# A change to a kernel

A Trainium2 kernel in Tile. Each change is traced through the code before it is run; then its result is given, and at the end why.

## The inputs

From the reference program:

~~~python
D_MODEL = 1024
BATCH = 1
SEQ = 512
DEPTH = 2
DEC_BATCH = 1
DEC_SEQ = 256
PAST_LEN = 128
ATT_HEADS = 4
ATT_QK_DIM = 64
ATT_V_DIM = 128
ATT_WIDTH = ATT_HEADS * ATT_V_DIM
LSTM_HEADS = 4
LSTM_QK_DIM = 64
LSTM_V_DIM = 128
LSTM_WIDTH = LSTM_HEADS * LSTM_V_DIM
MIX_WIDTH = ATT_WIDTH + LSTM_WIDTH
N_GATES = 4 * LSTM_HEADS
COL_WIDTHS = (ATT_HEADS * 2 * ATT_QK_DIM,
              ATT_HEADS * 2 * ATT_QK_DIM,
              ATT_WIDTH,
              LSTM_HEADS * LSTM_QK_DIM,
              LSTM_HEADS * LSTM_QK_DIM,
              LSTM_WIDTH,
              LSTM_WIDTH,
              N_GATES)
IN_WIDTH = 512 + 512 + 512 + 256 + 256 + 512 + 512 + 16
V_COLS = ((1024, 1536), (2048, 2560))
D_FF = 2816
CONV_WIDTH = 3
Q_BLOCK = 128
CHUNK = 128
ALPHA = (2 * DEPTH) ** 0.25
BETA = (8 * DEPTH) ** -0.25
EPS = 1e-5
kernel_name = "hybrid_diffattn_mlstm_encoder"
_drawn_inputs = setup_inputs
def setup_inputs(seed: int = 0) -> dict:
    key = jax.random.key(seed)
    ks = jax.random.split(key, 20)
    f32 = jnp.float32
    nrm = lambda k, shape: jax.random.normal(k, shape, f32)
    col = jnp.arange(IN_WIDTH)
    v_mask = ((col >= V_COLS[0][0]) & (col < V_COLS[0][1])) | ((col >= V_COLS[1][0]) & (col < V_COLS[1][1]))
    col_scale = jnp.where(v_mask, BETA, 1.0).astype(f32)
    w_in = nrm(ks[2], (DEPTH, D_MODEL, IN_WIDTH)) * (D_MODEL ** -0.5) * col_scale
    f_off = jnp.linspace(3.0, 6.0, LSTM_HEADS, dtype=f32)
    zero_h = jnp.zeros((LSTM_HEADS,), f32)
    gate_off = jnp.concatenate([zero_h, f_off, zero_h, f_off])
    gate_bias = gate_off + 0.1 * nrm(ks[3], (DEPTH, N_GATES))
    return {
        "x_prompt": nrm(ks[0], (BATCH, SEQ, D_MODEL)),
        "x_sample": nrm(ks[1], (DEC_BATCH, DEC_SEQ, D_MODEL)),
        "w_in": w_in,
        "gate_bias": gate_bias,
        "lam_q1": 0.1 * nrm(ks[4], (DEPTH, ATT_QK_DIM)),
        "lam_k1": 0.1 * nrm(ks[5], (DEPTH, ATT_QK_DIM)),
        "lam_q2": 0.1 * nrm(ks[6], (DEPTH, ATT_QK_DIM)),
        "lam_k2": 0.1 * nrm(ks[7], (DEPTH, ATT_QK_DIM)),
        "att_norm_g": 1.0 + 0.02 * nrm(ks[8], (DEPTH, ATT_WIDTH)),
        "lstm_norm_g": 1.0 + 0.02 * nrm(ks[9], (DEPTH, LSTM_WIDTH)),
        "w_out": nrm(ks[10], (DEPTH, MIX_WIDTH, D_MODEL)) * (MIX_WIDTH ** -0.5) * BETA,
        "ln1_g": 1.0 + 0.02 * nrm(ks[11], (DEPTH, D_MODEL)),
        "ln1_b": 0.02 * nrm(ks[12], (DEPTH, D_MODEL)),
        "w_gu": nrm(ks[13], (DEPTH, D_MODEL, 2 * D_FF)) * (D_MODEL ** -0.5) * BETA,
        "conv_w": nrm(ks[14], (DEPTH, CONV_WIDTH, D_FF)) * (CONV_WIDTH ** -0.5),
        "conv_b": 0.02 * nrm(ks[15], (DEPTH, D_FF)),
        "w_down": nrm(ks[16], (DEPTH, D_FF, D_MODEL)) * (D_FF ** -0.5) * BETA,
        "ln2_g": 1.0 + 0.02 * nrm(ks[17], (DEPTH, D_MODEL)),
        "ln2_b": 0.02 * nrm(ks[18], (DEPTH, D_MODEL)),
    }
def setup_inputs(seed=0):
    import zlib
    import numpy as np
    out = dict(_drawn_inputs(seed))
    spreads = {}
    factors = {'lam_q1': 4.501,
     'lam_q2': 2.992,
     'lam_k2': 2.793,
     'att_norm_g': 8.0,
     'lstm_norm_g': 8.0,
     'conv_b': 8.0}
    for name, (base, spread) in spreads.items():
        noise = np.random.default_rng([zlib.crc32(name.encode()), seed]).standard_normal(out[name].shape)
        drawn = base * np.exp(spread * noise) if base else spread * noise
        out[name] = __import__('jax').numpy.asarray(drawn.astype(out[name].dtype))
    for name, factor in factors.items():
        out[name] = (out[name] * factor).astype(out[name].dtype)
    return out
~~~

## The kernel

This version passes the check below.

~~~python
import math
from contextlib import ExitStack
import numpy as np
import concourse.bacc as bacc
import concourse.bass as bass
import concourse.tile as tile
from concourse import mybir
from concourse.bass_utils import run_bass_kernel_spmd
from concourse.masks import make_identity
F32 = mybir.dt.float32
F32R = mybir.dt.float32r
AF = mybir.ActivationFunctionType
ALU = mybir.AluOpType
PSUM = bass.MemoryType.PSUM
DEPTH = 2
SA, SB = 512, 256
T = SA + SB
NT = T // 128
D = 1024
DFF = 2816
NFF = DFF // 128
ALPHA = (2 * DEPTH) ** 0.25
EPS = 1e-5
BIG = 1e30
SEQS = ((0, 2), (2, 6))
FF_GROUPS = ((0, 6), (6, 12), (12, 18), (18, 22))
RING = 8
NPAIR = 6
NRAW = 3
WCOL = 1056
LAG = 2
class Weights:
    def __init__(self, nc, raw_pool, hl_pool, items):
        self.nc, self.raw_pool, self.hl_pool, self.items = nc, raw_pool, hl_pool, items
        self.raw, self.hl = {}, {}
        self.n_dma = self.n_conv = self.n_got = self.n_done = 0
    def _dma(self, i):
        ap, n, _ = self.items[i]
        t = self.raw_pool.tile([128, WCOL], F32, tag="raw", name=f"raw{i}")
        self.nc.sync.dma_start(t[:, :n], ap)
        self.raw[i] = t
    def _conv(self, i):
        _, n, dst = self.items[i]
        while self.n_dma <= i:
            self._dma(self.n_dma)
            self.n_dma += 1
        r = self.raw.pop(i)
        if dst is None:
            h = self.hl_pool.tile([128, WCOL], F32R, tag="wh", name=f"wh{i}")[:, :n]
            l = self.hl_pool.tile([128, WCOL], F32R, tag="wl", name=f"wl{i}")[:, :n]
            src = r[:, :n]
            self.hl[i] = (h, l)
        else:
            h, l = dst
            src = r[:, :n].rearrange("p (k t) -> p k t", k=8)
        self.nc.scalar.activation(h, src, AF.Identity)
        self.nc.vector.tensor_tensor(out=l, in0=src, in1=h.bitcast(F32), op=ALU.subtract)
        while self.n_dma < min(len(self.items), i + 1 + NRAW):
            self._dma(self.n_dma)
            self.n_dma += 1
    def pump(self):
        live = sum(1 for j in range(self.n_done, self.n_conv) if self.items[j][2] is None)
        while self.n_conv < len(self.items):
            if self.items[self.n_conv][2] is None:
                if live >= NPAIR:
                    break
                live += 1
            self._conv(self.n_conv)
            self.n_conv += 1
    def get(self, a):
        while self.items[self.n_got][2] is not None:
            self.n_got += 1
        i = self.n_got
        self.n_got += 1
        h, l = self.hl[i]
        return i, h.rearrange("p (a b) -> p a b", a=a), l.rearrange("p (a b) -> p a b", a=a)
    def done(self, i):
        self.hl.pop(i)
        self.n_done = i + 1
        self.pump()
def trunk(ctx, nc, tc, d, o, depth=DEPTH):
    V, S, G, PE = nc.vector, nc.scalar, nc.gpsimd, nc.tensor
    X = mybir.AxisListType.X
    cp = ctx.enter_context(tc.tile_pool(name="const", bufs=1))
    wr = ctx.enter_context(tc.tile_pool(name="wraw", bufs=NRAW))
    wh = ctx.enter_context(tc.tile_pool(name="whl", bufs=NPAIR))
    sm = ctx.enter_context(tc.tile_pool(name="small", bufs=4))
    pp = ctx.enter_context(tc.tile_pool(name="psum", bufs=1, space=PSUM))
    banks = {"d": 3, "s": 2, "t": 1, "u": 1, "L": 1}
    def P(tag, name):
        return pp.tile([128, 512], F32, tag=tag, name=name, bufs=banks[tag])
    actA = cp.tile([128, 8, 2, T], F32R, name="actA")
    items = []
    def unit(ap, n=1024):
        items.append((ap, n, None))
    for t in range(NT):
        tok = slice(t * 128, (t + 1) * 128)
        items.append((d["xT"][t], 1024, (actA[:, :, 0, tok], actA[:, :, 1, tok])))
        if t == 0:
            for u in range(4):
                unit(d["w_c1"][0, u], 1056)
    for l in range(depth):
        if l:
            for u in range(4):
                unit(d["w_c1"][l, u], 1056)
        for u in range(4):
            unit(d["w_av"][l, u])
        for h in range(4):
            unit(d["w_aq"][l, h])
            unit(d["w_ak"][l, h])
            if h == 0:
                for u in range(4):
                    unit(d["w_lv"][l, u])
        for u in range(4):
            unit(d["w_lo"][l, u])
        for hf in range(2):
            for u in range(4):
                unit(d["w_out"][l, hf, u])
        seq = []
        for gi, (f0, f1) in enumerate(FF_GROUPS):
            for f in range(f0, f1):
                seq.append(("f", f))
                if f == f0 and gi:
                    seq.append(("g", gi - 1))
        seq.append(("g", len(FF_GROUPS) - 1))
        for kind, i in seq:
            if kind == "f":
                unit(d["w_g"][l, i])
                unit(d["w_u"][l, i])
            else:
                f0, f1 = FF_GROUPS[i]
                for hf in range(2):
                    for u in range(f0 // 2, f1 // 2):
                        unit(d["w_down"][l, hf, u])
    ffn_seq = seq
    W = Weights(nc, wr, wh, items)
    W.pump()
    ident = cp.tile([128, 128], F32, name="ident")
    make_identity(nc, ident)
    dneg = cp.tile([128, 896], F32, name="dneg")
    G.iota(dneg, [[-1, 896]], base=384, channel_multiplier=1, allow_small_or_imprecise_dtypes=True)
    V.scalar_tensor_tensor(out=dneg, in0=dneg, scalar=-1.0, in1=dneg, op0=ALU.mult, op1=ALU.min)
    tri = cp.tile([128, 2, 128], F32, name="tri")
    G.memset(tri, 0.0)
    for di, sg in ((0, 1), (1, -1)):
        G.affine_select(out=tri[:, di, :], in_=tri[:, di, :], pattern=[[sg, 128]], compare_op=ALU.is_ge, fill=BIG, base=0, channel_multiplier=-sg)
    rmask = cp.tile([128, 384], F32, name="rmask")
    G.memset(rmask, 1.0)
    G.memset(rmask[:, ::128], 0.0)
    sel = cp.tile([64, 4, 128], F32, name="sel")
    G.memset(sel, 0.0)
    for di in range(2):
        for pr in range(2):
            for hh in range(2):
                s = sel[:, di * 2 + pr, hh * 64:(hh + 1) * 64]
                G.affine_select(out=s, in_=s, pattern=[[0, 64]], compare_op=ALU.not_equal, fill=1.0, base=-(di * 32 + pr * 2 + hh), channel_multiplier=1)
    mhalf = cp.tile([128, 8], F32, name="mhalf")
    G.memset(mhalf, -0.5)
    gbias = cp.tile([128, DEPTH, 16], F32, name="gbias")
    nc.sync.dma_start(gbias, d["gate_bias"].partition_broadcast(128))
    attg = cp.tile([128, DEPTH, 4], F32, name="attg")
    nc.sync.dma_start(attg, d["attg"])
    convw = cp.tile([128, DEPTH, NFF, 4], F32, name="convw")
    nc.sync.dma_start(convw, d["conv"])
    nlam = cp.tile([128, DEPTH], F32, name="nlam")
    again = cp.tile([128, DEPTH, 4], F32, name="again")
    with tc.tile_pool(name="lam", bufs=1, reuse_waits="tile") as lm:
        lamv = lm.tile([128, DEPTH, 4, 64], F32, name="lamv")
        nc.sync.dma_start(lamv, d["lam"].partition_broadcast(128))
        lprod = lm.tile([128, DEPTH, 2, 64], F32, name="lprod")
        V.tensor_tensor(out=lprod, in0=lamv[:, :, 0::2, :], in1=lamv[:, :, 1::2, :], op=ALU.mult)
        lsum = sm.tile([128, DEPTH, 2], F32, tag="lsum", name="lsum", bufs=1)
        V.reduce_sum(lsum, lprod, axis=X)
    S.activation(lsum, lsum, AF.Exp)
    V.tensor_tensor(out=nlam, in0=lsum[:, :, 1], in1=lsum[:, :, 0], op=ALU.subtract)
    for l in range(DEPTH):
        li = 0.8 - 0.6 * math.exp(-0.3 * l)
        V.tensor_scalar(nlam[:, l:l + 1], nlam[:, l:l + 1], -li, 1.0, op0=ALU.add, op1=ALU.mult)
        V.tensor_scalar(again[:, l, :], attg[:, l, :], 1.0 - li, 0.0, op0=ALU.mult, op1=ALU.add)
    def xh(k, t, p):
        return actA[:, k, p, t * 128:(t + 1) * 128]
    PASSES = ((0, 0), (0, 1), (1, 0))
    def tok_major(t, units, ps, cols):
        n = 0
        for u, (_, h, l) in enumerate(units):
            for kk in range(2):
                for a, b in PASSES:
                    PE.matmul(ps, xh(u * 2 + kk, t, a), (h, l)[b][:, kk, cols], start=n == 0, stop=n == 23)
                    n += 1
    def feat_major(unit_, psA, psB):
        _, h, l = unit_
        n = 0
        for k in range(8):
            for a, b in ((0, 0), (0, 1), (1, 0)):
                w = (h, l)[a][:, k, :]
                PE.matmul(psB, w, actA[:, k, b, 0:SB], start=n == 0, stop=n == 23)
                PE.matmul(psA, w, actA[:, k, b, SB:T], start=n == 0, stop=n == 23)
                n += 1
    def transposed_split(src, name, tag, hi, lo):
        ps = P(tag, name)
        for i in range(4):
            PE.transpose(ps[:, i * 128:(i + 1) * 128], src[:, i * 128:(i + 1) * 128], ident)
        pv = ps.rearrange("p (a b) -> p a b", a=4)
        S.activation(hi, pv, AF.Identity)
        V.tensor_tensor(out=lo, in0=pv, in1=hi.bitcast(F32), op=ALU.subtract)
    for l in range(depth):
        RA = ExitStack()
        ra = RA.enter_context(tc.tile_pool(name=f"ra{l}", bufs=1, reuse_waits="tile", side="right"))
        hq = ra.tile([128, NT, 512], F32, name="hq")
        av = ra.tile([128, NT, 512], F32, name="av")
        sQ = ra.tile([128, 2, T], F32R, name="sQ")
        sK = ra.tile([128, 2, T], F32R, name="sK")
        kL = ra.tile([128, T], F32R, name="kL")
        LP = ExitStack()
        lp = LP.enter_context(tc.tile_pool(name=f"lp{l}", bufs=1, reuse_waits="tile"))
        vaug = lp.tile([128, NT, 4, 129], F32, name="vaug")
        gt = lp.tile([128, NT, 2, 2, 4], F32, name="gt")
        cols = lp.tile([128, NT, 4, 8], F32, name="cols")
        aB = lp.tile([128, 2, 2, 6], F32, name="aB")
        ssq = lp.tile([128, NT, 4], F32, name="ssq")
        rsl = lp.tile([128, NT, 4], F32, name="rsl")
        cst = {}
        lstmg = lp.tile([128, 512], F32, name="lstmg")
        nc.sync.dma_start(lstmg, d["lstmg"][l].partition_broadcast(128))
        def dense(tag, evac):
            units = [W.get(2) for _ in range(4)]
            for t in range(NT):
                p = P("d", f"{tag}{t}")
                tok_major(t, units, p, slice(0, 512))
                evac(t, p)
                yield
            for u in units:
                W.done(u[0])
        def ev_av(t, p):
            S.copy(av[:, t, :], p)
        def ev_lv(t, p):
            if t == 0:
                G.memset(vaug[:, :, :, 128:129], 1.0)
            V.tensor_copy(vaug[:, t, :, 0:128], p.rearrange("p (h v) -> p h v", h=4))
        def lstm_in():
            units = [W.get(2) for _ in range(4)]
            for t in range(NT):
                p1, p2 = P("d", f"c1a{t}"), P("d", f"c1b{t}")
                tok_major(t, units, p1[:, :272], slice(0, 272))
                tok_major(t, units, p2[:, :256], slice(272, 528))
                S.copy(hq[:, t, 0:256], p1[:, 0:256])
                V.tensor_tensor(out=gt[:, t].rearrange("p a b c -> p (a b c)"), in0=p1[:, 256:272], in1=gbias[:, l, :], op=ALU.add)
                S.activation(hq[:, t, 256:512], p2[:, :256], AF.Identity, scale=0.125)
                yield
            for u in units:
                W.done(u[0])
        def gates():
            GP = ExitStack()
            gp = GP.enter_context(tc.tile_pool(name=f"gp{l}", bufs=1, reuse_waits="tile"))
            f = gt[:, :, :, 1, :]
            g1 = gp.tile([128, NT, 2, 4], F32, name="g1")
            g2 = gp.tile([128, NT, 2, 4], F32, name="g2")
            g3 = gp.tile([128, NT, 2, 4], F32, name="g3")
            V.tensor_scalar(g1, f, 0.0, 1.0, op0=ALU.min, op1=ALU.mult)
            V.tensor_scalar(g2, f, 0.0, 1.0, op0=ALU.max, op1=ALU.mult)
            V.tensor_tensor(out=g1, in0=g1, in1=g2, op=ALU.subtract)
            S.activation(g1, g1, AF.Exp)
            V.tensor_scalar(g2, g1, 1.0, 1.0, op0=ALU.add, op1=ALU.mult)
            S.activation(g3, g2, AF.Ln)
            gs = gp.tile([128, NT, 2, 2, 32], F32, name="gs")
            G.memset(gs, 0.0)
            V.tensor_copy(gs[:, :, 0, :, 0:4], gt[:, :, :, 0, :])
            V.scalar_tensor_tensor(out=g1.rearrange("p a b c -> p (a b c)"), in0=g2.rearrange("p a b c -> p (a b c)"), scalar=-1.0,
                                   in1=g1.rearrange("p a b c -> p (a b c)"), op0=ALU.add, op1=ALU.subtract)
            V.reciprocal(g2, g2)
            V.tensor_tensor(out=g1, in0=g1, in1=g2, op=ALU.mult)
            V.tensor_tensor(out=g3, in0=g3, in1=g1, op=ALU.subtract)
            V.tensor_scalar(g1, f, 0.0, 1.0, op0=ALU.min, op1=ALU.mult)
            V.tensor_tensor(out=gs[:, :, 1, :, 0:4], in0=g1, in1=g3, op=ALU.subtract)
            ig = gp.tile([64, T], F32, name="ig")
            lf = gp.tile([64, T], F32, name="lf")
            mo = gp.tile([64, T], F32, name="mo")
            bc = gp.tile([64, T], F32, name="bc")
            t1 = gp.tile([128, T], F32, name="t1")
            t2 = gp.tile([128, T], F32, name="t2")
            mpe = gp.tile([64, 2, 6], F32, name="mpe")
            ae = gp.tile([64, 6], F32, name="ae")
            for c0, c1 in ((0, 4), (4, 6)):
                ps = P("t", f"gT{c0}")
                n = (c1 - c0) * 128
                for t in range(c0, c1):
                    PE.transpose(ps[:, (t - c0) * 128:(t - c0 + 1) * 128], gs[:, t].rearrange("p a b c -> p (a b c)"), ident)
                S.copy(ig[:, c0 * 128:c1 * 128], ps[0:64, :n])
                V.tensor_copy(lf[:, c0 * 128:c1 * 128], ps[64:128, :n])
            yield
            def rev(ap, a, b):
                return ap[:, b - 1:a - 1 if a else None:-1]
            for a, b in ((0, 384), (384, 768)):
                V.tensor_tensor_scan(bc[0:32, a:b], rmask[0:32, :], lf[0:32, a:b], 0.0, op0=ALU.mult, op1=ALU.add)
                V.tensor_tensor_scan(rev(bc[32:64], a, b), rmask[32:64, :], rev(lf[32:64], a, b), 0.0, op0=ALU.mult, op1=ALU.add)
            for a, b in ((0, SB), (SB, T)):
                V.tensor_tensor_scan(mo[0:32, a:b], lf[0:32, a:b], ig[0:32, a:b], 0.0, op0=ALU.add, op1=ALU.max)
                V.tensor_tensor_scan(rev(mo[32:64], a, b), rev(lf[32:64], a, b), rev(ig[32:64], a, b), 0.0, op0=ALU.add, op1=ALU.max)
            yield
            mp, me = mpe[:, 0, :], mpe[:, 1, :]
            V.memset(mp, 0.0)
            V.tensor_copy(mp[0:32, 1:2], mo[0:32, 127:128])
            V.tensor_copy(mp[0:32, 3:6], mo[0:32, 383::128][:, 0:3])
            V.tensor_copy(mp[32:64, 0:1], mo[32:64, 128:129])
            V.tensor_copy(mp[32:64, 2:5], mo[32:64, 384::128])
            V.tensor_copy(t2[0:64, :], mo)
            mr = lf
            V.tensor_tensor(out=mr, in0=mo, in1=bc, op=ALU.subtract)
            nc.sync.dma_start(d["scr_m"][l, 0:4], mr[0:4])
            nc.sync.dma_start(d["scr_m"][l, 4:8], mr[32:36])
            V.tensor_copy(me[0:32], mr[0:32, 127::128])
            V.tensor_copy(me[32:64], mr[32:64, 0::128])
            V.tensor_tensor(out=t1[0:64, :], in0=ig, in1=bc, op=ALU.subtract)
            def v6(ap):
                return ap.rearrange("p (a b) -> p a b", a=6)
            V.tensor_tensor(out=v6(t1[64:128]), in0=mp.unsqueeze(2).to_broadcast([64, 6, 128]), in1=v6(mr), op=ALU.subtract)
            V.tensor_tensor(out=v6(t2[64:128]), in0=v6(t1[0:64]), in1=me.unsqueeze(2).to_broadcast([64, 6, 128]), op=ALU.subtract)
            V.tensor_tensor(out=ae, in0=mp, in1=me, op=ALU.subtract)
            S.activation(ae, ae, AF.Exp)
            ps = P("t", "aB")
            for i in range(4):
                PE.matmul(ps[:, i * 6:(i + 1) * 6], sel[:, i, :], ae, start=True, stop=True)
            V.tensor_copy(aB.rearrange("p a b c -> p (a b c)"), ps[:, 0:24])
            yield
            for c0, c1 in ((0, 4), (4, 6)):
                for ti, src in ((0, t1), (1, t2)):
                    ps = P("t", f"colT{c0}{ti}")
                    for t in range(c0, c1):
                        PE.transpose(ps[:, (t - c0) * 128:(t - c0 + 1) * 128], src[:, t * 128:(t + 1) * 128], ident)
                    pv = ps[:, :(c1 - c0) * 128].rearrange("p (t k d h) -> p t k d h", k=2, d=2, h=32)
                    for k in range(2):
                        dst = cols[:, c0:c1, ti * 2 + k, :].rearrange("p t (d h) -> p t d h", d=2)
                        if ti == 0 and k == 0:
                            S.copy(dst, pv[:, :, k, :, 0:4])
                        else:
                            S.activation(dst, pv[:, :, k, :, 0:4], AF.Exp, scale=-1.0 if (ti, k) == (1, 0) else 1.0)
                    yield
            GP.close()
        def lstm_states(lc):
            chains = []
            for s0, s1 in SEQS:
                for di in range(2):
                    order = list(range(s0, s1)) if di == 0 else list(range(s1 - 1, s0 - 1, -1))
                    chains.append((di, list(zip(order[:-1], order[1:]))))
            for step in range(3):
                for di, ch in chains:
                    if step >= len(ch):
                        continue
                    c, nxt = ch[step]
                    ke = lc.tile([128, 4, 64], F32, tag="ke", name=f"ke{c}{di}", bufs=2)
                    V.tensor_tensor(out=ke, in0=hq[:, c, 256:512].rearrange("p (h e) -> p h e", h=4),
                                    in1=cols[:, c, 3, di * 4:(di + 1) * 4].unsqueeze(2).to_broadcast([128, 4, 64]), op=ALU.mult)
                    ps = P("L", f"cu{c}{di}")
                    for h in range(4):
                        pr, hh = h // 2, h % 2
                        PE.matmul(ps[hh * 64:(hh + 1) * 64, pr * 256:pr * 256 + 129], ke[:, h, :], vaug[:, c, h, :], start=True, stop=True)
                    cs = lc.tile([128, 2, 129], F32, tag="cst", name=f"cst{nxt}{di}", bufs=8)
                    pv = ps.rearrange("p (a b) -> p a b", a=2)[:, :, 0:129]
                    if step == 0:
                        V.tensor_copy(cs, pv)
                    else:
                        for pr in range(2):
                            V.scalar_tensor_tensor(out=cs[:, pr, :], in0=cst[di, c][:, pr, :], scalar=aB[:, di, pr, c:c + 1], in1=pv[:, pr, :], op0=ALU.mult, op1=ALU.add)
                    cst[di, nxt] = cs
                    yield
        def lstm_out(lc, c):
            tok = slice(c * 128, (c + 1) * 128)
            pt = lc.tile([128, 2, 4, 128], F32, tag="pt", name=f"pt{c}", bufs=2)
            nc.sync.dma_start(pt.rearrange("p a b j -> p (a b) j"), d["scr_m"][l, :, tok].partition_broadcast(128))
            for di in range(2):
                G.tensor_tensor(out=pt[:, di], in0=pt[:, di], in1=tri[:, di, :].unsqueeze(1).to_broadcast([128, 4, 128]), op=ALU.add)
                for h in range(4):
                    S.activation(pt[:, di, h, :], pt[:, di, h, :], AF.Exp, bias=cols[:, c, 0, di * 4 + h:di * 4 + h + 1], scale=-1.0)
            ps = P("t", f"qkT{c}")
            for i in range(4):
                PE.transpose(ps[:, i * 128:(i + 1) * 128], hq[:, c, i * 128:(i + 1) * 128], ident)
            qkt = lc.tile([128, 4, 128], F32, tag="qkt", name=f"qkt{c}", bufs=1)
            S.copy(qkt, ps.rearrange("p (a b) -> p a b", a=4))
            for hh in range(2):
                ps = P("L", f"kq{c}{hh}")
                r = slice(hh * 64, hh * 64 + 64)
                for pr in range(2):
                    PE.matmul(ps[:, pr * 128:(pr + 1) * 128], qkt[r, 2 + pr, :], qkt[r, pr, :], start=True, stop=True)
                pth = pt[:, :, hh::2, :]
                V.tensor_tensor(out=pth, in0=ps[:, 0:256].rearrange("p (a b) -> p a b", a=2).unsqueeze(1).to_broadcast([128, 2, 2, 128]), in1=pth, op=ALU.mult)
            yield
            dirs = [di for di in range(2) if (di, c) in cst]
            qet = lc.tile([128, 4, 128], F32, tag="qet", name=f"qet{c}", bufs=1)
            ps = P("t", f"qeT{c}")
            for di in dirs:
                qe = lc.tile([128, 4, 64], F32, tag="qe", name=f"qe{c}{di}", bufs=2)
                V.tensor_tensor(out=qe, in0=hq[:, c, 0:256].rearrange("p (h e) -> p h e", h=4),
                                in1=cols[:, c, 1, di * 4:(di + 1) * 4].unsqueeze(2).to_broadcast([128, 4, 64]), op=ALU.mult)
                qf = qe.rearrange("p h e -> p (h e)")
                for pr in range(2):
                    i = di * 2 + pr
                    PE.transpose(ps[:, i * 128:(i + 1) * 128], qf[:, pr * 128:(pr + 1) * 128], ident)
            a, b = dirs[0] * 2, dirs[-1] * 2 + 2
            S.copy(qet[:, a:b, :], ps.rearrange("p (a b) -> p a b", a=4)[:, a:b, :])
            yield
            for h in range(4):
                pr, r = h // 2, slice((h % 2) * 64, (h % 2) * 64 + 64)
                pn = P("L", f"num{c}{h}")
                for di in range(2):
                    w = pn[:, di * 256:di * 256 + 129]
                    first = di not in dirs
                    if not first:
                        PE.matmul(w, qet[r, di * 2 + pr, :], cst[di, c][r, pr, :], start=True, stop=False)
                    PE.matmul(w, pt[:, di, h, :], vaug[:, c, h, :], start=first, stop=True)
                den = sm.tile([128, 2], F32, tag="den", name=f"den{c}{h}")
                V.scalar_tensor_tensor(out=den, in0=pn[:, 128::256], scalar=-1.0, in1=cols[:, c, 2, h::4], op0=ALU.mult, op1=ALU.max)
                V.tensor_tensor(out=den, in0=pn[:, 128::256], in1=den, op=ALU.max)
                V.reciprocal(den, den)
                hs = hq[:, c, h * 128:(h + 1) * 128]
                S.activation(hs, pn[:, 0:128], AF.Identity, scale=den[:, 0:1])
                V.scalar_tensor_tensor(out=hs, in0=pn[:, 256:384], scalar=den[:, 1:2], in1=hs, op0=ALU.mult, op1=ALU.add)
                jk = lc.tile([128, 128], F32, tag="jk", name=f"jk{c}{h}", bufs=2)
                S.activation(jk, hs, AF.Square, accum_out=ssq[:, c, h:h + 1])
                if h % 2:
                    yield
            V.tensor_scalar(rsl[:, c], ssq[:, c], 1.0 / 128, EPS, op0=ALU.mult, op1=ALU.add)
            G.tensor_tensor(out=rsl[:, c], in0=rsl[:, c], in1=mhalf[:, 0:4], op=ALU.pow)
            for h in range(4):
                hs = hq[:, c, h * 128:(h + 1) * 128]
                V.scalar_tensor_tensor(out=hs, in0=hs, scalar=rsl[:, c, h:h + 1], in1=lstmg[:, h * 128:(h + 1) * 128], op0=ALU.mult, op1=ALU.mult)
            yield
        def att_in(h):
            qs = 0.125 * 2.0 ** (8.0 * (h + 1) / 4)
            uq, uk = W.get(8), W.get(8)
            pB = P("d", f"aqkB{h}")
            lo_, hi_ = slice(0, 64), slice(64, 128)
            for ui, uu in ((0, uq), (1, uk)):
                pA = P("d", f"aqkA{h}{ui}")
                pBu = pB[:, ui * 256:(ui + 1) * 256]
                feat_major(uu, pA, pBu)
                W.done(uu[0])
                for ps, tk in ((pBu, slice(0, SB)), (pA, slice(SB, T))):
                    if ui == 0:
                        S.activation(sQ[lo_, 0, tk], ps[lo_], AF.Identity, scale=qs)
                        S.activation(sQ[hi_, 1, tk], ps[hi_], AF.Identity, scale=qs)
                        V.scalar_tensor_tensor(out=sQ[hi_, 0, tk], in0=ps[lo_], scalar=qs, in1=sQ[lo_, 0, tk].bitcast(F32), op0=ALU.mult, op1=ALU.subtract)
                        V.scalar_tensor_tensor(out=sQ[lo_, 1, tk], in0=ps[hi_], scalar=qs, in1=sQ[hi_, 1, tk].bitcast(F32), op0=ALU.mult, op1=ALU.subtract)
                    else:
                        S.copy(sK[lo_, 0, tk], ps[lo_])
                        S.copy(sK[hi_, 1, tk], ps[hi_])
                        S.copy(sK[hi_, 0, tk], ps[lo_])
                        S.copy(sK[lo_, 1, tk], ps[hi_])
                        V.tensor_tensor(out=kL[lo_, tk], in0=ps[lo_], in1=sK[lo_, 0, tk].bitcast(F32), op=ALU.subtract)
                        V.tensor_tensor(out=kL[hi_, tk], in0=ps[hi_], in1=sK[hi_, 1, tk].bitcast(F32), op=ALU.subtract)
        def att(h):
            slope = 2.0 ** (-8.0 * (h + 1) / 4)
            for s0, s1 in SEQS:
                nq = s1 - s0
                n = nq * 128
                keys = slice(s0 * 128, s1 * 128)
                pu = P("u", f"u{h}{s0}")
                ssu = sm.tile([128, 4], F32, tag="ssu", name=f"ssu{h}{s0}")
                sm0 = sm.tile([128, 4], F32, tag="sm0", name=f"sm0{h}{s0}")
                for qt in range(nq):
                    qtok = slice((s0 + qt) * 128, (s0 + qt + 1) * 128)
                    tp = ra.tile([128, 2, 512], F32, tag="tp", name=f"tp{h}{s0}{qt}", bufs=2)
                    mx = sm.tile([128, 2], F32, tag="mx", name=f"mx{h}{s0}{qt}")
                    su = sm.tile([128, 2], F32, tag="su", name=f"su{h}{s0}{qt}")
                    for c in range(2):
                        ps = P("s", f"s{h}{s0}{qt}{c}")
                        r = slice(c * 64, (c + 1) * 64)
                        PE.matmul(ps[:, :n], sQ[:, c, qtok], sK[:, c, keys], start=True, stop=False)
                        PE.matmul(ps[:, :n], sQ[r, c, qtok], kL[r, keys], start=False, stop=True)
                        V.tensor_tensor_reduce(out=tp[:, c, :n], in0=ps[:, :n], in1=dneg[:, 384 - 128 * qt:384 - 128 * qt + n], scale=1.0, scalar=-3e38,
                                               op0=ALU.add, op1=ALU.max, accum_out=mx[:, c:c + 1])
                    V.tensor_scalar(mx, mx, -slope, 1.0, op0=ALU.mult, op1=ALU.mult)
                    for c in range(2):
                        S.activation(tp[:, c, :n], tp[:, c, :n], AF.Exp, bias=mx[:, c:c + 1], scale=slope, accum_out=su[:, c:c + 1])
                    cc = sm.tile([128, 1], F32, tag="cc", name=f"cc{h}{s0}{qt}")
                    V.reciprocal(cc, su[:, 1:2])
                    V.scalar_tensor_tensor(out=cc, in0=su[:, 0:1], scalar=nlam[:, l:l + 1], in1=cc, op0=ALU.mult, op1=ALU.mult)
                    V.tensor_copy(sm0[:, qt:qt + 1], su[:, 0:1])
                    V.scalar_tensor_tensor(out=tp[:, 0, :n], in0=tp[:, 1, :n], scalar=cc, in1=tp[:, 0, :n], op0=ALU.mult, op1=ALU.add)
                    pa = P("t", f"aT{h}{s0}{qt}")
                    for st in range(nq):
                        PE.transpose(pa[:, st * 128:(st + 1) * 128], tp[:, 0, st * 128:(st + 1) * 128], ident)
                    aT = ra.tile([128, 512], F32, tag="aT", name=f"aT{h}{s0}{qt}", bufs=2)
                    S.copy(aT[:, :n], pa[:, :n])
                    for st in range(nq):
                        PE.matmul(pu[:, qt * 128:(qt + 1) * 128], aT[:, st * 128:(st + 1) * 128], av[:, s0 + st, h * 128:(h + 1) * 128], start=st == 0, stop=st == nq - 1)
                    jk = ra.tile([128, 128], F32, tag="jk", name=f"jka{h}{s0}{qt}", bufs=1)
                    S.activation(jk, pu[:, qt * 128:(qt + 1) * 128], AF.Square, accum_out=ssu[:, qt:qt + 1])
                    yield
                V.tensor_scalar(ssu[:, :nq], ssu[:, :nq], 1.0 / 128, 1.0, op0=ALU.mult, op1=ALU.mult)
                V.tensor_tensor(out=sm0[:, :nq], in0=sm0[:, :nq], in1=sm0[:, :nq], op=ALU.mult)
                V.scalar_tensor_tensor(out=ssu[:, :nq], in0=sm0[:, :nq], scalar=EPS, in1=ssu[:, :nq], op0=ALU.mult, op1=ALU.add)
                G.tensor_tensor(out=ssu[:, :nq], in0=ssu[:, :nq], in1=mhalf[:, 0:nq], op=ALU.pow)
                ao = ra.tile([128, 512], F32, tag="aT", name=f"ao{h}{s0}", bufs=2)
                V.tensor_tensor(out=ao[:, :n].rearrange("p (a b) -> p a b", b=128), in0=pu[:, :n].rearrange("p (a b) -> p a b", b=128),
                                in1=ssu[:, :nq].unsqueeze(2).to_broadcast([128, nq, 128]), op=ALU.mult)
                pt_ = P("t", f"aoT{h}{s0}")
                for qt in range(nq):
                    PE.transpose(pt_[:, qt * 128:(qt + 1) * 128], ao[:, qt * 128:(qt + 1) * 128], ident)
                S.activation(av[:, s0:s1, h * 128:(h + 1) * 128], pt_[:, :n].rearrange("p (a b) -> p a b", b=128), AF.Identity, scale=again[:, l, h:h + 1])
        def weave(*gens):
            live = [[0, n, i, g] for i, (g, n) in enumerate(gens)]
            while live:
                e = min(live, key=lambda e: ((e[0] + 0.5) / e[1], e[2]))
                e[0] += 1
                if next(e[3], live) is live:
                    live.remove(e)
        def chain(*gens):
            for g in gens:
                yield from g
        weave((lstm_in(), 7))
        weave((gates(), 8), (dense("av", ev_av), 7))
        CPX = ExitStack()
        lc = CPX.enter_context(tc.tile_pool(name=f"lc{l}", bufs=1, reuse_waits="tile"))
        att_in(0)
        weave((att(0), 7), (dense("lv", ev_lv), 7))
        att_in(1)
        weave((att(1), 7), (chain(lstm_states(lc), lstm_out(lc, 0), lstm_out(lc, 1)), 19))
        att_in(2)
        weave((att(2), 7), (chain(*[lstm_out(lc, c) for c in range(2, NT)]), 21))
        CPX.close()
        LP.close()
        LB = ExitStack()
        lb = LB.enter_context(tc.tile_pool(name=f"lb{l}", bufs=1, reuse_waits="tile"))
        actB = lb.tile([128, 8, 2, T], F32R, name="actB")
        def split_att(h):
            src = av[:, :, h * 128:(h + 1) * 128]
            hi, lo = (actB[:, h, i, :].rearrange("p (t q) -> p t q", t=NT) for i in range(2))
            for a, b in SEQS:
                S.copy(hi[:, a:b], src[:, a:b])
                V.tensor_tensor(out=lo[:, a:b], in0=src[:, a:b], in1=hi[:, a:b].bitcast(F32), op=ALU.subtract)
            yield
        def ev_lo(t, p):
            tok = slice(t * 128, (t + 1) * 128)
            e = ra.tile([128, 512], F32, tag="sg", name=f"sg{t}", bufs=1)
            S.activation(e, p, AF.Exp, scale=-1.0)
            V.tensor_scalar(e, e, 1.0, 1.0, op0=ALU.add, op1=ALU.mult)
            V.reciprocal(e, e)
            V.tensor_tensor(out=e, in0=e, in1=hq[:, t, :], op=ALU.mult)
            transposed_split(e, f"loT{t}", "L", actB[:, 4:8, 0, tok], actB[:, 4:8, 1, tok])
        att_in(3)
        weave((att(3), 7), (dense("lo", ev_lo), 7), (chain(*[split_att(h) for h in range(3)]), 4))
        weave((split_att(3), 1))
        RA.close()
        RB = ExitStack()
        rb = RB.enter_context(tc.tile_pool(name=f"rb{l}", bufs=1, reuse_waits="tile", side="right"))
        acc = rb.tile([128, NT, 1024], F32, name="acc")
        lng = rb.tile([128, 1024], F32, name="lng")
        lnb = rb.tile([128, 1024], F32, name="lnb")
        xres = d["x"] if l == 0 else d["scr_x"]
        for t in range(NT):
            nc.sync.dma_start(acc[:, t, :], xres[t * 128:(t + 1) * 128])
        nc.sync.dma_start(lng, d["ln1_g"][l].partition_broadcast(128))
        nc.sync.dma_start(lnb, d["ln1_b"][l].partition_broadcast(128))
        stats = {}
        def half_stats(t, hf, nm):
            if hf == 0:
                stats[t] = sm.tile([128, 2, 6], F32, tag="bs", name=f"bs{nm}{t}", bufs=NT)
            V.bn_stats(stats[t][:, hf, :], acc[:, t, hf * 512:(hf + 1) * 512])
        def layer_norm(t, nm):
            a = acc[:, t, :]
            mv = sm.tile([128, 2], F32, tag="mv", name=f"mv{nm}{t}")
            rs = sm.tile([128, 1], F32, tag="rs", name=f"rs{nm}{t}")
            V.bn_aggr(mv, stats.pop(t))
            G.tensor_scalar(rs, mv[:, 1:2], EPS, 1.0, op0=ALU.add, op1=ALU.mult)
            G.tensor_tensor(out=rs, in0=rs, in1=mhalf[:, 0:1], op=ALU.pow)
            V.scalar_tensor_tensor(out=a, in0=a, scalar=mv[:, 0:1], in1=lng, op0=ALU.subtract, op1=ALU.mult)
            V.scalar_tensor_tensor(out=a, in0=a, scalar=rs, in1=lnb, op0=ALU.mult, op1=ALU.add)
        def to_actA(t, nm):
            tok = slice(t * 128, (t + 1) * 128)
            for i in range(2):
                transposed_split(acc[:, t, i * 512:(i + 1) * 512], f"{nm}T{t}{i}", "tu"[i], actA[:, 4 * i:4 * i + 4, 0, tok], actA[:, 4 * i:4 * i + 4, 1, tok])
        for hf in range(2):
            units = [W.get(2) for _ in range(4)]
            for t in range(NT):
                p = P("d", f"wo{hf}{t}")
                n = 0
                for u, (_, wh_, wl_) in enumerate(units):
                    for kk in range(2):
                        k = u * 2 + kk
                        for a, b in PASSES:
                            PE.matmul(p, actB[:, k, a, t * 128:(t + 1) * 128], (wh_, wl_)[b][:, kk, :], start=n == 0, stop=n == 23)
                            n += 1
                z = acc[:, t, hf * 512:(hf + 1) * 512]
                if t == NT - 1:
                    for u in units:
                        W.done(u[0])
                V.scalar_tensor_tensor(out=z, in0=z, scalar=ALPHA, in1=p, op0=ALU.mult, op1=ALU.add)
                half_stats(t, hf, f"a{l}")
                if hf:
                    layer_norm(t, f"a{l}")
                    if t >= LAG:
                        to_actA(t - LAG, f"y{l}")
        for t in range(NT - LAG, NT):
            to_actA(t, f"y{l}")
        FT = ExitStack()
        ft = FT.enter_context(tc.tile_pool(name=f"ft{l}", bufs=2, reuse_waits="tile"))
        def ff_tile(f):
            ug, uu = W.get(8), W.get(8)
            pg, pu, pb = P("d", f"g{f}"), P("L" if f % 2 else "d", f"up{f}"), P("s", f"gb{f}")
            feat_major(ug, pg, pb[:, 0:256])
            W.done(ug[0])
            feat_major(uu, pu, pb[:, 256:512])
            W.done(uu[0])
            w0, w1, w2, cb = (convw[:, l, f, i:i + 1] for i in range(4))
            c = ft.tile([128, T], F32, tag="c", name=f"c{f}")
            hm = ft.tile([128, T], F32, tag="hm", name=f"hm{f}")
            for ps, a, b in ((pb, 0, SB), (pg, SB, T)):
                n = b - a
                S.activation(c[:, a:b], ps[:, 0:n], AF.Identity, bias=cb, scale=w1)
                V.scalar_tensor_tensor(out=c[:, a + 1:b], in0=ps[:, 0:n - 1], scalar=w0, in1=c[:, a + 1:b], op0=ALU.mult, op1=ALU.add)
                V.scalar_tensor_tensor(out=c[:, a:b - 1], in0=ps[:, 1:n], scalar=w2, in1=c[:, a:b - 1], op0=ALU.mult, op1=ALU.add)
            S.activation(c, c, AF.Gelu)
            V.tensor_tensor(out=hm[:, 0:SB], in0=pb[:, 256:512], in1=c[:, 0:SB], op=ALU.mult)
            V.tensor_tensor(out=hm[:, SB:T], in0=pu, in1=c[:, SB:T], op=ALU.mult)
            hi, lo = actB[:, f % RING, 0, :], actB[:, f % RING, 1, :]
            S.activation(hi, hm, AF.Identity)
            V.tensor_tensor(out=lo, in0=hm, in1=hi.bitcast(F32), op=ALU.subtract)
        def down(gi):
            f0, f1 = FF_GROUPS[gi]
            last = gi == len(FF_GROUPS) - 1
            nn = (f1 - f0) * 3
            us = [[W.get(2) for _ in range((f1 - f0) // 2)] for _ in range(2)] if last else None
            for step in ([(hf, t) for t in range(NT) for hf in range(2)] if last else [(hf, t) for hf in range(2) for t in range(NT)]):
                hf, t = step
                if not last and t == 0:
                    units = [W.get(2) for _ in range((f1 - f0) // 2)]
                elif last:
                    units = us[hf]
                p = P("d" if last else "tu"[(hf * NT + t) % 2], f"dn{gi}{hf}{t}")
                n = 0
                for u, (_, wh_, wl_) in enumerate(units):
                    for kk in range(2):
                        sl = (f0 + u * 2 + kk) % RING
                        for a, b in PASSES:
                            PE.matmul(p, actB[:, sl, a, t * 128:(t + 1) * 128], (wh_, wl_)[b][:, kk, :], start=n == 0, stop=n == nn - 1)
                            n += 1
                z = acc[:, t, hf * 512:(hf + 1) * 512]
                if t == NT - 1 and (hf or not last):
                    for u in (us[0] + us[1] if last else units):
                        W.done(u[0])
                if gi == 0:
                    V.scalar_tensor_tensor(out=z, in0=z, scalar=ALPHA, in1=p, op0=ALU.mult, op1=ALU.add)
                else:
                    V.tensor_tensor(out=z, in0=z, in1=p, op=ALU.add)
                if last:
                    half_stats(t, hf, f"b{l}")
                if last and hf:
                    layer_norm(t, f"b{l}")
                    rows = slice(t * 128, (t + 1) * 128)
                    if l < depth - 1:
                        nc.sync.dma_start(d["scr_x"][rows], acc[:, t, :])
                        if t >= LAG:
                            to_actA(t - LAG, f"x{l}")
                    elif t < SB // 128:
                        nc.sync.dma_start(o["out_1_dram"][rows], acc[:, t, :])
                    else:
                        nc.sync.dma_start(o["out_0_dram"][(t * 128 - SB):(t * 128 - SB + 128)], acc[:, t, :])
        first_down = True
        for kind, i in ffn_seq:
            if kind == "f":
                ff_tile(i)
            else:
                if first_down:
                    nc.sync.dma_start(lng, d["ln2_g"][l].partition_broadcast(128))
                    nc.sync.dma_start(lnb, d["ln2_b"][l].partition_broadcast(128))
                    first_down = False
                down(i)
        if l < depth - 1:
            for t in range(NT - LAG, NT):
                to_actA(t, f"x{l}")
        FT.close()
        LB.close()
        RB.close()
def _layout(x_prompt, x_sample, w_in, gate_bias, lam_q1, lam_k1, lam_q2, lam_k2, att_norm_g, lstm_norm_g, w_out,
            ln1_g, ln1_b, w_gu, conv_w, conv_b, w_down, ln2_g, ln2_b):
    c = np.ascontiguousarray
    x = np.concatenate([x_sample[0], x_prompt[0]], axis=0)
    L = w_in.shape[0]
    def rows2(w):
        k, n = w.shape[1:]
        return c(w.reshape(L, k // 256, 2, 128, n).transpose(0, 1, 3, 2, 4)).reshape(L, k // 256, 128, 2 * n)
    def halves(w):
        return c(np.stack([rows2(w[:, :, :512]), rows2(w[:, :, 512:])], axis=1))
    def colblocks(w):
        m = w.shape[2] // 128
        return c(w.reshape(L, 8, 128, m, 128).transpose(0, 3, 2, 1, 4)).reshape(L, m, 128, 1024)
    a = {
        "x": c(x),
        "xT": c(x.reshape(NT, 128, 8, 128).transpose(0, 3, 2, 1)).reshape(NT, 128, 1024),
        "w_c1": rows2(np.concatenate([w_in[:, :, 1536:1792], w_in[:, :, 3072:3088], w_in[:, :, 1792:2048]], axis=2)),
        "w_lv": rows2(w_in[:, :, 2048:2560]),
        "w_av": rows2(w_in[:, :, 1024:1536]),
        "w_lo": rows2(w_in[:, :, 2560:3072]),
        "w_aq": colblocks(w_in[:, :, 0:512]),
        "w_ak": colblocks(w_in[:, :, 512:1024]),
        "w_out": halves(w_out),
        "w_g": colblocks(w_gu[:, :, :DFF]),
        "w_u": colblocks(w_gu[:, :, DFF:]),
        "w_down": halves(w_down),
        "gate_bias": c(gate_bias),
        "lam": c(np.stack([lam_q1, lam_k1, lam_q2, lam_k2], axis=1)),
        "attg": c(att_norm_g.reshape(L, 4, 128).transpose(2, 0, 1)),
        "lstmg": c(lstm_norm_g),
        "conv": c(np.concatenate([conv_w, conv_b[:, None]], axis=1).reshape(L, 4, NFF, 128).transpose(3, 0, 2, 1)),
        "ln1_g": c(ln1_g), "ln1_b": c(ln1_b), "ln2_g": c(ln2_g), "ln2_b": c(ln2_b),
    }
    return a
def build(arrays, depth=DEPTH):
    nc = bacc.Bacc("TRN2", target_bir_lowering=False, num_devices=1, dynamic_dma_scratch_size=1024)
    d = {k: nc.dram_tensor(f"in_{k}_dram", v.shape, F32, kind="ExternalInput").ap() for k, v in arrays.items()}
    o = {"out_0_dram": nc.dram_tensor("out_0_dram", (SA, D), F32, kind="ExternalOutput").ap(),
         "out_1_dram": nc.dram_tensor("out_1_dram", (SB, D), F32, kind="ExternalOutput").ap()}
    d["scr_m"] = nc.dram_tensor("scr_m", (DEPTH, 8, T), F32, kind="Internal").ap()
    d["scr_x"] = nc.dram_tensor("scr_x", (T, D), F32, kind="Internal").ap()
    with tile.TileContext(nc) as tc:
        with ExitStack() as ctx:
            trunk(ctx, nc, tc, d, o, depth)
    return nc
def kernel(**inputs):
    arrays = _layout(**{k: np.asarray(v) for k, v in inputs.items()})
    nc = build(arrays)
    r = run_bass_kernel_spmd(nc, [{f"in_{k}_dram": v for k, v in arrays.items()}], core_ids=[0])
    return (r.results[0]["out_0_dram"][None], r.results[0]["out_1_dram"][None])
~~~

## The check

Each version is built for the chip and then run in the instruction-level simulator with its race detector on. The run must end, and the outputs must be finite and agree with the reference within bounds. A version can fail by a data race, a semaphore race, a deadlock, NaN or inf, wrong values, a read of memory that it has not written, or a refusal by the build. The simulator fills memory that was never written with NaN and refuses most reads of bytes that still belong to an earlier tile. Tile gives a tile its slot at its first write; tiles of one tag take their slots in the order in which the code first writes them, while other ready work may be reordered; a deadlock over slots is found when the kernel is built.

## Change 1, to the kernel above

~~~diff
--- before.py
+++ after.py
@@ -350,7 +350,7 @@
                     ke = lc.tile([128, 4, 64], F32, tag="ke", name=f"ke{c}{di}", bufs=2)
                     V.tensor_tensor(out=ke, in0=hq[:, c, 256:512].rearrange("p (h e) -> p h e", h=4),
                                     in1=cols[:, c, 3, di * 4:(di + 1) * 4].unsqueeze(2).to_broadcast([128, 4, 64]), op=ALU.mult)
-                    ps = P("L", f"cu{c}{di}")
+                    ps = P("Lt"[di], f"cu{c}{di}")
                     for h in range(4):
                         pr, hh = h // 2, h % 2
                         PE.matmul(ps[hh * 64:(hh + 1) * 64, pr * 256:pr * 256 + 129], ke[:, h, :], vaug[:, c, h, :], start=True, stop=True)
@@ -377,7 +377,7 @@
             qkt = lc.tile([128, 4, 128], F32, tag="qkt", name=f"qkt{c}", bufs=1)
             S.copy(qkt, ps.rearrange("p (a b) -> p a b", a=4))
             for hh in range(2):
-                ps = P("L", f"kq{c}{hh}")
+                ps = P("Lt"[hh], f"kq{c}{hh}")
                 r = slice(hh * 64, hh * 64 + 64)
                 for pr in range(2):
                     PE.matmul(ps[:, pr * 128:(pr + 1) * 128], qkt[r, 2 + pr, :], qkt[r, pr, :], start=True, stop=True)
@@ -400,7 +400,7 @@
             yield
             for h in range(4):
                 pr, r = h // 2, slice((h % 2) * 64, (h % 2) * 64 + 64)
-                pn = P("L", f"num{c}{h}")
+                pn = P("Lt"[h % 2], f"num{c}{h}")
                 for di in range(2):
                     w = pn[:, di * 256:di * 256 + 129]
                     first = di not in dirs
~~~

### Trace

1. The diff, in order.
 - `lstm_states`: `ps` for `cu{c}{di}` moves from tag "L" to "L" for di 0 and "t" for di 1.
 - `lstm_out`, kq loop: `kq{c}{hh}` goes to "L" for hh 0, "t" for hh 1.
 - `lstm_out`, head loop: `num{c}{h}` goes to "L" for even h, "t" for odd h.
 All tiles are [128, 512] F32, one bank. Tags t, L have `bufs` 1 each. Totals stay 3+2+1+1+1 = 8 banks. No shape or index changes.

2. Tag names. `"Lt"[0]` is "L", `"Lt"[1]` is "t"; both are keys of `banks`. `di`, `hh` and `h % 2` are each 0 or 1, so no index error arises and no new slot is reserved.

3. Could a one-slot tag deadlock in `lstm_states`? Per chain step the code writes ke, four matmuls into ps, then the evacuation `V.tensor_copy(cs, pv)` or two `scalar_tensor_tensor`, then yields. Every access of `cu` lies before the yield. The woven partner `att(1)` uses "t" for `aT{h}{s0}{qt}`: transposes, then `S.copy(aT[:, :n], pa[:, :n])`, also all before its yield. `aoT` is written and read within one resume as well. So no "t" tile is live across a switch there.

4. `lstm_out`, first segment, c = 0. Order: `qkT0` on "t", transposes, `S.copy(qkt, ...)` as its last read; `kq00` on "L", 2 matmuls, read by V; `kq01` on "t", which waits for the `S.copy` of `qkT0`, issued earlier. The matmuls of `kq01` need qkt, which is that same copy. The V multiply reads it before the yield. Nothing is held.

5. Second segment: `ps = P("t", f"qeT{c}")` is created after the yield. It is first written by the transpose, which needs `kq01` released by the V multiply, issued earlier. Does the `P("t")` call precede another t-tile's first write while `qeT` is open? Between its first transpose and `S.copy(qet...)` only V multiplies and transposes occur, no other "t" tile. It closes before the yield.

6. Head loop: h=0 on "L", h=1 on "t", then yield after h=1. `num` tiles are read by den, `S.activation(hs, pn[:, 0:128])` and the final V op before the yield. For h=1 the slot "t" is free after `S.copy(qet...)` and the reads of whatever aT or aoT the partner wrote between. h=2 waits on h=0's V read, h=3 on h=1's and on whatever aT or aoT the partner wrote between; each of those finishes from earlier code. Could PE's in-order queue invert? The first writes of one tag's tiles keep code order, and each release depends only on work before it in the code. The partner's `pa` transposes need `tp` from V, also earlier. No cycle.

7. Other open "t" users in the woven period: `gates` and its t tiles precede; `lv` dense uses "d"; `lo` uses "L" during att(3), after `lstm_out` is exhausted. `att(2)` runs with chunks 2..5, the same pattern as step 6. `pu`, tag "u", stays open across yields but is untouched.

8. Uninitialised PSUM. `cu` writes columns 0..128 and 256..384 on both partition halves; `pv` reads `[:, :, 0:129]`, the same columns. kq reads 0:256, both written. num reads 0:129 and 256:385. For edge chunks one direction lacks a state: `start=first`, still written by the pt matmul. Covered. `qeT` for c=0: chunk 0 has only di 1, as order reversed (1,0) gives cst[1,0]; a=2, b=4, so only the written columns are copied.

9. has_written bits in a reused "t" bank. The Trainium skill's PSUM page states that a start matmul clears the bits of the whole bank on the quadrants it writes. In num, di 0's group ends (stop) before di 1's start; groups are sequential, so the clear harms only bits no longer used. In `cu`, each matmul is start and stop alone. A transpose's leftover bits in "t" are cleared by the next start. fp32 transposes into "t" after an accumulation: each has its own start semantics and does not accumulate, as already occurs after gates' `aB` matmuls in "t".

10. Bank conflicts. Can PE write num1 in "t" while V or S reads num0 in "L"? Distinct banks, so no collision. PE on "t" against the prior tile's reader: slot reuse makes it wait for the release, which depends on all accessors. With both banks active, `den` has 4 bufs of its own, `jk` 2, in code order. `hs` slices of hq for h are disjoint by head; hq's q half was already consumed by `qe` and by the qkT transposes, tracked by Tile.

11. SBUF effects: none. The kq multiply in place on `pth` uses distinct `hh::2` heads; hh 0 and 1 touch different slices.

12. Weighing: arithmetic is unchanged, and the bank count is 8. The riskiest new access is the odd-head `num` write into "t" amid att's `aT` traffic; `S.copy(aT[:, :n], pa[:, :n])` before att's yield closes it. A pass is forecast.

Verdict before the run: it passes the check (chance of passing: 95 in 100).

### Result

The version passed the check.

## Why change 1 passed

A near version failed with a data race:

~~~text
PsumBankConflict: PSUM bank conflict (core 0): PE WRITE(den0_1749) and the earlier PE WRITE(den0_1749) both use PSUM bank 3, partitions 0-31, and nothing orders them: the earlier instruction is PE instruction #1049 and engine PE is only synchronized with PE instructions through #1044. PSUM collision: two Tensor Engine matmuls from different row tiles (stationary operands at SBUF partitions 0 and 64, tiling mode 64x128) write the same PSUM bank quadrant (partitions 0-127 and 0-127) without ordering. The PE array runs different row tiles of one tiling mode concurrently; on trn2 this is NRT error 1004 (PSUM_COLLISION) at 4 or more fp32 columns per matmul and silently wrong sums at 1-2 columns.
[cut]
~~~

From that version to this one:

~~~diff
--- before.py
+++ after.py
@@ -399,31 +399,24 @@
             S.copy(qet[:, a:b, :], ps.rearrange("p (a b) -> p a b", a=4)[:, a:b, :])
             yield
-            pd = P("t", f"den{c}")
-            den = sm.tile([128, 2, 4], F32, tag="den", name=f"den{c}")
-            for di in range(2):
-                pn = P("L", f"num{c}{di}")
-                for h in range(4):
-                    pr, r = h // 2, slice((h % 2) * 64, (h % 2) * 64 + 64)
-                    w, wd = pn[:, h * 128:(h + 1) * 128], pd[:, di * 4 + h:di * 4 + h + 1]
+            for h in range(4):
+                pr, r = h // 2, slice((h % 2) * 64, (h % 2) * 64 + 64)
+                pn = P("Lt"[h % 2], f"num{c}{h}")
+                for di in range(2):
+                    w = pn[:, di * 256:di * 256 + 129]
                     first = di not in dirs
                     if not first:
-                        PE.matmul(w, qet[r, di * 2 + pr, :], cst[di, c][r, pr, 0:128], start=True, stop=False)
-                        PE.matmul(wd, qet[r, di * 2 + pr, :], cst[di, c][r, pr, 128:129], start=True, stop=False)
-                    PE.matmul(w, pt[:, di, h, :], vaug[:, c, h, 0:128], start=first, stop=True)
-                    PE.matmul(wd, pt[:, di, h, :], vaug[:, c, h, 128:129], start=first, stop=True)
-                dv, pdv = den[:, di, :], pd[:, di * 4:di * 4 + 4]
-                V.scalar_tensor_tensor(out=dv, in0=pdv, scalar=-1.0, in1=cols[:, c, 2, di * 4:di * 4 + 4], op0=ALU.mult, op1=ALU.max)
-                V.tensor_tensor(out=dv, in0=pdv, in1=dv, op=ALU.max)
-                V.reciprocal(dv, dv)
-                for h in range(4):
-                    hs = hq[:, c, h * 128:(h + 1) * 128]
-                    w, sc = pn[:, h * 128:(h + 1) * 128], den[:, di, h:h + 1]
-                    if di == 0:
-                        S.activation(hs, w, AF.Identity, scale=sc)
-                    else:
-                        V.scalar_tensor_tensor(out=hs, in0=w, scalar=sc, in1=hs, op0=ALU.mult, op1=ALU.add)
-                        jk = lc.tile([128, 128], F32, tag="jk", name=f"jk{c}{h}", bufs=2)
-                        S.activation(jk, hs, AF.Square, accum_out=ssq[:, c, h:h + 1])
-                yield
+                        PE.matmul(w, qet[r, di * 2 + pr, :], cst[di, c][r, pr, :], start=True, stop=False)
+                    PE.matmul(w, pt[:, di, h, :], vaug[:, c, h, :], start=first, stop=True)
+                den = sm.tile([128, 2], F32, tag="den", name=f"den{c}{h}")
+                V.scalar_tensor_tensor(out=den, in0=pn[:, 128::256], scalar=-1.0, in1=cols[:, c, 2, h::4], op0=ALU.mult, op1=ALU.max)
+                V.tensor_tensor(out=den, in0=pn[:, 128::256], in1=den, op=ALU.max)
+                V.reciprocal(den, den)
+                hs = hq[:, c, h * 128:(h + 1) * 128]
+                S.activation(hs, pn[:, 0:128], AF.Identity, scale=den[:, 0:1])
+                V.scalar_tensor_tensor(out=hs, in0=pn[:, 256:384], scalar=den[:, 1:2], in1=hs, op0=ALU.mult, op1=ALU.add)
+                jk = lc.tile([128, 128], F32, tag="jk", name=f"jk{c}{h}", bufs=2)
+                S.activation(jk, hs, AF.Square, accum_out=ssq[:, c, h:h + 1])
+                if h % 2:
+                    yield
             V.tensor_scalar(rsl[:, c], ssq[:, c], 1.0 / 128, EPS, op0=ALU.mult, op1=ALU.add)
             G.tensor_tensor(out=rsl[:, c], in0=rsl[:, c], in1=mhalf[:, 0:4], op=ALU.pow)
~~~

The easiest place to break is two PE row tiles writing one PSUM bank. For odd heads `r` starts at partition 64, for even heads at 0, so `PE.matmul(w, qet[r, ...], cst[di, c][r, pr, :], ...)` changes row tile with `h`. The message and the Trainium skill's PSUM page give the rule: different row tiles of one tiling mode must not write one bank quadrant unordered.

Here `pn = P("Lt"[h % 2], f"num{c}{h}")` sits inside the head loop. Both directions of one tile share the same `r`, and heads 0 and 1 land in two banks. Head 2 reuses "L" only after the V and S reads of head 0, so the slot release orders PE. The kq loop is alike: one `r` per `kq{c}{hh}` tile.

The near version put `pd = P("t", f"den{c}")` outside both loops and `pn` outside the head loop. Head 0 wrote `wd` from partition 0 and head 1 from partition 64 with no reader between, which fits the reported den0 pair (the message does not name the heads): two PE writes, bank 3, stationary operands at 0 and 64. Chunk 0 has only di 1 in `dirs`, so the pair is likely heads of that direction. Its `pn` shared four heads the same way, but the shown message does not name it.

The slots close as well: every "t" tile is read out before its generator yields.

The trace in hindsight. Steps 3 to 6 decided slots: each "L" or "t" tile is written and read before the yield. The release that step 10 quotes, waiting for all accessors, also orders successive heads in one bank. But the trace never asked about two PE writes from row tiles 0 and 64; step 10 weighs PE only against readers, and step 12 names only the odd-head write amid aT traffic. So the outcome was reached without testing the sharpest risk. The pass settles, for the simulator, the PE-order doubt in step 6 and the bit and coverage doubts in steps 8 and 9. The chip was not run.

To carry over. When a change moves which PSUM tile half-height (64-row) matmuls write, list the stationary start partition and the tiling mode of every matmul per bank, and check that two different row tiles of one tiling mode meet in one bank quadrant only with a slot release, another wait or an explicit drain between them.
